# A change to a kernel

A Trainium2 kernel in raw Bass. Each change is traced through the code before it is run; then its result is given, and at the end why.

## The inputs

From the reference program:

~~~python
D_MODEL = 1024
BATCH = 1
SEQ = 256
DEPTH = 2
HEAD_DIM = 64
RET_HEADS = (3 * D_MODEL // 8) // HEAD_DIM
MOBA_HEADS = (3 * D_MODEL // 8) // HEAD_DIM
CONV_GROUPS = (D_MODEL // 4) // HEAD_DIM
RET_WIDTH = RET_HEADS * HEAD_DIM
MOBA_WIDTH = MOBA_HEADS * HEAD_DIM
CONV_WIDTH = CONV_GROUPS * HEAD_DIM
MIX_WIDTH = RET_WIDTH + MOBA_WIDTH + CONV_WIDTH
IN_WIDTH = 4 * RET_WIDTH + 3 * MOBA_WIDTH + 2 * CONV_WIDTH
D_FF = ((8 * D_MODEL // 3 + 255) // 256) * 256
RET_CHUNK = 256
RET_ROT_BASE = 10000.0
MOBA_BLOCK = 256
MOBA_TOPK = 3
MOBA_QBLOCK = 128
ROPE_THETA = 500000.0
ROPE_DIMS = HEAD_DIM // 4
CONV_KERNEL = 31
FFN_RES_WEIGHT = 0.5
EPS = 1e-6
PAD_MULT = 256
ROPE_DIM = HEAD_DIM // 4
Q_BLOCK = 128
NEG_INF = -1e30
RMS_EPS = 1e-6
NSA_HEADS = 4
NSA_CMP_LEN = 32
NSA_CMP_STRIDE = 16
NSA_CMP_HIDDEN = 128
NSA_SEL_LEN = 64
NSA_SEL_TOPK = 16
NSA_WINDOW = 512
NSA_FORCE_SCORE = 1e4
DIL_PATTERNS = ((128, 1), (512, 4), (2048, 16))
DIL_HEADS_PER_GROUP = 2
def setup_inputs(seed=0):
    out = dict(first_inputs(seed))
    for name, value in second_inputs(seed + 1).items():
        if name != "x":
            out[name + "_2"] = value
    return out
def setup_inputs(seed=0):
    import zlib
    import numpy as np
    out = dict(_drawn_inputs(seed))
    spreads = {}
    factors = {'ffn1_norm': 3.795,
     'conv_b': 2.842,
     'conv_ln_g': 5.642,
     'conv_ln_b': 6.081,
     'ffn2_norm': 5.314,
     'final_norm': 2.775,
     'norm_g_2': 3.057,
     'nsa_cmp_pe_2': 7.726}
    for name, (base, spread) in spreads.items():
        noise = np.random.default_rng([zlib.crc32(name.encode()), seed]).standard_normal(out[name].shape)
        drawn = base * np.exp(spread * noise) if base else spread * noise
        out[name] = jnp.asarray(drawn.astype(out[name].dtype))
    for name, factor in factors.items():
        out[name] = (out[name] * factor).astype(out[name].dtype)
    return out
~~~

## The kernel

This version passes the check below. Parts that the changes do not touch are left out, as marked.

~~~python
import concourse.bass as bass
from concourse import mybir
import numpy as np
from contextlib import ExitStack
F32 = mybir.dt.float32
F32R = mybir.dt.float32r
I32 = mybir.dt.int32
ALU = mybir.AluOpType
ACT = mybir.ActivationFunctionType
AX = mybir.AxisListType
P = 128
D = 1024
FF = 2816
S = 256
NEG = -1e30
EPS = 1e-6
# ... lines 17 to 19 left out
    at, out = 0, {}
# ... lines 21 to 24 left out
def constants():
# ... lines 26 to 72 left out
    c[:, cols["phalf"][0]] = -0.5
    c[:, cols["phalf"][0] + 1] = np.pi / 2
    return c
NR = 4
NH = 6
FFN_DEPTH, MIX_DEPTH = (3, 0), (4, 1)
TAIL = 3
# ... lines 80 to 85 stand in the diff
           for i in (range(4, 6) if gate else range(4))]
SUBS = ["f1", "m", "f2"] * 2 + ["F1", "M", "F2"] * 2
WO_TILES = ((3, 4), (5, 0), (6, 7), (1, 2))
WO_SEQ = ((0, 1), (0, 0), (1, 0), (1, 1), (2, 0), (3, 0), (2, 1), (3, 1))
# ... lines 90 to 96 left out
class Weights:
    def __init__(self, A):
        self.A, self.units, self.ada_at = A, [], 0
        ada = [0] * 3 + ADA_BY
        for si, kind in enumerate(SUBS):
# ... lines 102 to 107 left out
            elif kind in ("F1", "F2"):
                b = int(kind[1]) - 1
                W = A["ffn_w_in_2"][l, b]
# ... lines 111 to 124 left out
        self.landed, sums = [], [0] * NR
# ... lines 126 to 128 left out
    def gemm(self, label, W, K, *cols):
        w = sum(n for _, n in cols)
        for k0 in range(0, K, 4):
            n, at, src = min(4, K - k0), 0, []
# ... lines 133 to 136 left out
    def ada(self, upto, a, b):
        n = upto - self.ada_at
        for m in range(n):
            q, half = divmod(self.ada_at, 2)
            s, i = ADA_SEQ[q]
            l, j = divmod(s, 3)
            W = self.A["ada_w_2"][l]
            self.units.insert(a + (b - a) * (2 * m + 1) // (2 * n) + m, dict(
                kind="a", label=None, nk=4, w=512, q=q, half=half,
                src=[(wview(W, 4 * half, 4, (6 * j + i) * 512, 512), 0, 512)]))
# ... lines 147 to 158 left out
    def mix1(self, l):
        A = self.A
        for n in ORDER1:
            self.gemm(n, A["w_in"][l], 8, L1CH[n])
        W = A["w_out"][l]
# ... lines 164 to 167 left out
    def mix2(self, l, ada):
        A = self.A
        W = A["mix_w_in_2"][l]
# ... lines 171 to 178 left out
        W = A["mix_w_out_2"][l]
        for two in (((0, 0, 4),), ((1, 0, 2), (0, 4, 2)), ((0, 6, 2), (1, 2, 2)), ((1, 4, 4),)):
# ... lines 181 to 186 left out
class Memory:
    def __init__(self, nc, ctx):
        self.nc, self.top, self.end = nc, (nc.sbuf_base + 63) // 64 * 64, 0
# ... lines 190 to 194 left out
        self.ident, self.ones, self.tri, self.phalf = C("ident"), C("ones"), C("tri"), C("phalf")
# ... lines 196 to 203 left out
        sb, at = self.sb, self.at
# ... lines 205 to 208 left out
        self.raw = [sb(f"raw{i}", [P, 2048]) for i in range(NR)]
        self.wh = [sb(f"wh{i}", [P, 1024], F32R) for i in range(NH)]
        self.wl = [sb(f"wl{i}", [P, 1024], F32R) for i in range(NH)]
# ... lines 212 to 219 left out
        self.gaB = [sb(f"gaB{i}", [P, D]) for i in range(2)]
# ... lines 221 to 224 left out
        self.ssq = sb("ssq", [P, 8])
        self.ms = sb("ms", [P, 8])
        self.rr = sb("rr", [P, 4])
# ... lines 228 to 233 left out
        self.xg = at("xg", [P, 2, D], F32, self.top)
# ... lines 235 to 237 left out
        self.junk = sb("junk", [P, 512])
# ... lines 239 to 282 left out
        self.rows1 = at("rows1", [P, 128], F32, rows)
# ... lines 284 to 291 left out
        self.two = [ctx.enter_context(nc.psum_tensor(n, [P, 1024], F32)) for n in ("ps01", "ps23", "s45", "ps67")]
        self.s45 = self.two[2]
        self.ps = [self.two[b // 2][:, 512 * (b % 2):512 * (b % 2) + 512] for b in range(8)]
# ... lines 295 to 302 left out
        self.end = max(self.end, self.top)
        return t
class Sem:
    def __init__(self, handle, engine):
        self.handle, self.engine, self.n, self.at = handle, engine, 0, {}
class Landed:
    def __init__(self, handle):
        self.handle, self.engine, self.n = handle, None, 0
class Signals:
    def __init__(self, sem):
        self.sub, self.turned, self.prod = (Sem(sem(n), "PE") for n in ("s_sub", "s_turned", "s_prod"))
        self.hi, self.act = (Sem(sem(n), "ACT") for n in ("s_hi", "s_act"))
# ... lines 315 to 320 stand in the diff
            Landed(sem(n)) for n in ("s_cst0", "s_cst", "s_rows1", "s_rows2", "s_misc", "s_foxb", "s_gain", "s_out"))
        self.w1 = [Landed(sem(f"s_w1{i}")) for i in range(2)]
class Quiet:
# ... lines 324 to 331 left out
class Order:
    engine = None
    def __init__(self, k, e, count):
# ... lines 335 to 337 left out
        self.sub_of, self.lo_at, self.later = {}, {}, []
        self.free = [None] * 8
        self.tbank, self.ring4 = 6, 0
        self.reduces, self.reduced, self.ada, self.to_split = [], -1, {}, []
        self.xr = {(t, h): (self.s.x[t], 16) for t in range(2) for h in range(2)}
        self.sq, self.junk, self.rr_at = {}, None, None
        self.x_hi, self.x_lo, self.v_at = {}, {}, {}
# ... lines 345 to 347 left out
        self.rt_free, self.gab_free, self.col_free = None, [None, None], [None, None, None]
        self.jobs, self.posts = [], []
        self.foxb_free, self.x_sum = None, None
        self.set_up, self.transfers = False, 0
        self.half = None
        self.rows_scaled = None
        self.depth = FFN_DEPTH
    def new(self, sem, name):
        self.ids[name] = self.ids.get(name, 0) + 1
        return sem, (name, self.ids[name])
    def wait_ge(self, *events):
        for ev in events:
            if ev is None or self.count:
                continue
            sem, key = ev
            if sem.engine is None:
                value, at, who = key, key, sem
            else:
                (value, at), who = sem.at[key], sem.engine
            if self.seen.get(who, 0) < at:
                self.e.wait_ge(sem.handle, value)
                self.seen[who] = at
    def then_inc(self, ins, event):
        sem, key = event
        ins.then_inc(sem.handle, 1)
        self.place += 1
        if self.count:
            assert key not in sem.at, key
            sem.n += 1
            sem.at[key] = (sem.n, self.place)
    def take(self, label, lowered=True):
# ... lines 379 to 384 left out
        hs, nk, un = self.sub_of[j]
        assert un["label"] == label, (un["label"], label)
        return j, hs, nk, un["w"]
    def ahead(self, n=None, behind=None):
        n = self.depth[0] if n is None else n
        behind = self.depth[1] if behind is None else behind
        while self.wsub < self.taken + n and self.made < len(self.k.w.subs):
            w = self.wsub
            self.make()
            if len(self.later) > behind:
                self.lower()
            if self.wsub > w:
                self.split_sums()
        while len(self.later) > behind:
            self.lower()
    def make(self):
        subs = self.k.w.subs
        u, k0, nk = subs[self.made]
        un = self.k.w.units[u]
        self.made += 1
        last = k0 + nk == un["nk"]
# ... lines 406 to 415 left out
        for k in range(k0, k0 + nk):
            kk = 4 * un["half"] + k
# ... lines 418 to 434 left out
        j, u, k0, nk, w, last = self.later.pop(0)
# ... lines 436 to 475 left out
        self.free[b] = (self.s.vec, ("modsum", q)) if i in (2, 3) else done
# ... lines 477 to 491 left out
    def gemm_sub(self, label, banks, X, kpos, K, ready):
        j, hs, nk, w = self.take(label)
# ... lines 494 to 496 left out
    def sub(self, j, hs, nk, w, banks, X, kpos, K, ready):
# ... lines 498 to 505 left out
        self.free[b] = (self.s.vec, ("cols2", "cols3", "posf")[i])
# ... lines 507 to 516 left out
    def square(self, t, h):
        done = self.new(self.s.act, "sq")
        self.square_part(t, h, done)
        self.sq[t, h] = self.junk = done
# ... lines 521 to 525 left out
        self.rr_at = done
# ... lines 527 to 534 left out
    def prep_turn(self, h, bb):
        p = self.prep_new(h, bb)
        self.turn_x(h, p, range(2))
        return p
    def turn_x(self, h, p, rows):
        pass
    def prep_hi(self, p, nx):
        for k, b, tk in p:
            done = self.new(self.s.act, "xh")
            self.x_hi_plain(k, b, tk, nx, done)
            self.x_hi[k] = self.x_hi[k + 1] = done
    def x_hi_plain(self, k, b, tk, nx, done):
        pass
    def prep_lo(self, p, nx):
        for k, b, tk in p:
            done = self.new(self.s.vec, "xl")
            self.x_lo_plain(k, b, nx, self.x_hi[k], done)
            self.free[b] = self.x_lo[k] = self.x_lo[k + 1] = done
# ... lines 553 to 566 stand in the diff
        self.turn_x(0, p0, range(2))
        self.turn_x(1, p1, (1,))
        self.prep_hi(p0 + p1, nx)
        self.prep_lo(p0 + p1, nx)
        self.square(1, 1)
        self.row_scale()
    def normed(self, t, nx):
        if nx[0] == "mod":
            self.row_scale(t, 1)
# ... lines 576 to 582 stand in the diff
            summed, self.rr_at = self.new(self.s.vec, "ms"), self.new(self.s.pow, "rr")
            self.scale_two(t, summed, self.rr_at)
    def gain_x(self, n, t, h):
        self.xg_at[t, h] = self.new(self.s.vec, "xg")
        self.gain_x_part(n, t, h, self.xg_at[t, h])
        if t and h:
            self.gab_free[1 - n] = self.xg_at[t, h]
# ... lines 590 to 599 left out
    def last_norm(self, t):
        pass
# ... lines 602 to 609 left out
    def turn_scaled(self, s, t, at, two=False):
# ... lines 611 to 624 left out
        self.free[b] = (self.s.act if p < 2 else self.s.vec, ("v", s, t, p))
# ... lines 626 to 645 left out
    def skewed(self, label, banks):
        nx, add_1, late = self.half
# ... lines 648 to 650 left out
        b0, b1 = self.next_t(), self.next_t()
        two = nx[0] == "final"
# ... lines 653 to 710 left out
    def add_x(self, t, h, b, tok, ga, between=lambda: None):
        done = self.new(self.s.vec, "x")
        if isinstance(ga, tuple):
            gained = self.new(self.s.vec, "gained")
            self.gain_part(t, h, b, tok, ga[0], gained)
            tok = gained
            self.gab_free[ga[0] % 2] = gained
        between()
        self.add_part(t, h, b, tok, ga, done)
        self.free[b] = self.xr[t, h] = done
    def gain_part(self, t, h, b, tok, s, done):
        pass
    def add_part(self, t, h, b, tok, ga, done):
        pass
    def into_x(self, label, banks2, X, K, ready, ga, nx, hook, start=None, td=None):
        plain, turned, p = nx[0] == "plain", False, None
        for h in range(2):
            b, k = start[h] if start else (banks2(), 0)
            end = K if h == 0 else max(k, K - (4 if plain else 2 * TAIL))
            while k < end:
                n, td = self.gemm_sub(label, b, X, k, K, ready)
                k += n
                hook(h, k)
                if h == 1 and k == 4 and plain:
                    self.prep(0, nx)
                    turned = True
            if h == 0:
                b0 = b
                if isinstance(ga, tuple):
                    self.need_ada(ga[0], 6)
# ... lines 741 to 755 left out
        two = [self.take(label) for _ in range((K - k) // 2)]
        self.ahead(NH - TAIL if not plain else 3, 0)
        first, last = (self.s.prod, ("tail", two[0][0])), (self.s.sub, two[-1][0])
        self.x_sum = last
        self.tail(0, two, b[0], X, k, K, ready)
        if plain and not turned:
            p = self.prep_turn(0, {0: self.next_t()})
        self.add_x(0, 1, b[0], first, ga)
        if p:
            self.prep_hi(p, nx)
        if nx[0] == "final":
            self.gain_x(nx[1], 0, 1)
        self.square(0, 1)
        if nx[0] == "final" and nx[2] is not None:
# ... lines 770 to 776 stand in the diff
                self.prep_lo(p, nx)
            self.leave(nx, b0)
            return
        self.normed(0, nx)
        def add_1(between=lambda: None):
            self.add_x(1, 1, b[1], last, ga, between)
# ... lines 783 to 793 stand in the diff
        self.depth = FFN_DEPTH
        def banks():
            b = (ring[0] % 6, (ring[0] + 1) % 6)
            ring[0] += 2
            return b
        def whole(label, b):
            k = 0
            while k < 8:
                n, td = self.gemm_sub(label, b, self.k.X, k, 8, self.XW)
# ... lines 803 to 854 left out
    def gate(self, t, b, w, tg, rs, done):
# ... lines 856 to 867 left out
    def attention(self, groups, fill, last, short=False):
# ... lines 869 to 956 left out
        self.free[7] = group.done = tl
# ... lines 958 to 967 left out
        st.need, st.rdy, st.gate, st.vw = (), None, None, list(vw)
# ... lines 969 to 971 left out
    def post(self, f, lag=LAG):
        self.posts.append((self.taken + lag, f))
# ... lines 974 to 992 left out
        self.free[b] = tl
# ... lines 994 to 996 left out
    def turn_heads(self, z, nb, dst, after, scale=1.0):
        out = []
        for b0 in range(0, nb, 2):
# ... lines 1000 to 1025 left out
    def heads_out(self, dst, zi, after, scale=1.0):
# ... lines 1027 to 1058 left out
            def post():
                b = self.next_t()
                tk, tp = self.new(s.turned, "u"), self.new(s.act, "u")
                self.turn_u(b, u[1], tk, tp)
                self.zt_free[1] = tk
                self.free[b] = tp
                conv["tok"] = [tp, tp]
# ... lines 1066 to 1070 left out
                def post():
                    rdy[n] = self.heads_out(m.qk[n], zi, r)
# ... lines 1073 to 1127 left out
        normed = (s.act, ("normed", l))
# ... lines 1129 to 1144 left out
        last = [None]
# ... lines 1146 to 1222 left out
    def mix2(self, l, a, nx):
# ... lines 1224 to 1238 left out
        def n1_done(b, tk):
# ... lines 1240 to 1248 left out
            def post():
                rdy["qn"], tkq = self.turn_heads(lambda i, t: z[:, t, i * P:(i + 1) * P], 2, m.qn, [rdy["ro"]])
                self.zt_free[0] = tkq
                for j, b in enumerate((self.next_t(), 4, 5, self.next_t())):
                    tk, kdr[j] = self.new(s.turned, "kd"), self.new(s.act, "kd")
                    self.turn_kd(l, j, b, tk, kdr[j])
# ... lines 1255 to 1262 stand in the diff
                r = self.heads_in(b, tk, zi, rot, False)
                def post():
                    rdy[n] = self.heads_out(m.qk[n], zi, r)
                self.post(post)
# ... lines 1267 to 1274 left out
        def fv_done(b, tk):
# ... lines 1276 to 1282 left out
            def post():
                self.fox_sums(l, 6, self.zt_free[0])
                self.free[6] = (s.vec, ("fa", l, 2))
# ... lines 1286 to 1335 left out
        self.free[b] = (s.vec, ("vbd", l, 3))
# ... lines 1337 to 1346 left out
        self.free[6] = (s.act, ("cmppT", l))
# ... lines 1348 to 1408 left out
        banks = [(2 - last_b[0], 3 - last_b[0]), last_b, (4, 5)]
# ... lines 1410 to 1424 left out
        ready = lambda k: (yt[k // 2], None)
# ... lines 1426 to 1473 left out
        self.free[5], self.junk = (self.s.vec, "cols1"), (self.s.act, "tables")
# ... lines 1475 to 1489 left out
    def store(self, t):
        pass
    def stored(self):
        pass
class Tensor(Order):
    engine = "PE"
    def transpose(self, out, src):
# ... lines 1497 to 1504 stand in the diff
        self.wait_ge(self.free[b], (s.rows2, 112))
        if i == 0:
            self.then_inc(self.transpose(m.ps[b][:, 0:128], m.rows2[:, :]), (s.turned, "rows2"))
# ... lines 1508 to 1512 left out
    def sub(self, j, hs, nk, w, banks, X, kpos, K, ready):
        m, s, e = self.m, self.s, self.e
        for k in range(nk):
            kk = kpos + k
            hi, lo = m.wh[hs][:, k * w:(k + 1) * w], m.wl[hs][:, k * w:(k + 1) * w]
            x_hi, x_lo = ready(kk)
            for t in range(2):
                o = m.ps[banks[t]][:, 0:w]
                self.wait_ge(self.lo_at[j], x_hi, self.free[banks[t]] if kk == 0 else None)
                e.matmul(o, X[0](kk, t), hi, start=kk == 0, stop=False)
                e.matmul(o, X[0](kk, t), lo, start=False, stop=False)
                self.wait_ge(x_lo)
                ins = e.matmul(o, X[1](kk, t), hi, start=False, stop=kk == K - 1)
        self.then_inc(ins, (s.sub, j))
    def tail(self, t, two, b, X, k, K, ready):
        m, s, e = self.m, self.s, self.e
        o, kk = m.ps[b], k
        for j, hs, nk, w in two:
            for i in range(nk):
                hi, lo = m.wh[hs][:, i * w:(i + 1) * w], m.wl[hs][:, i * w:(i + 1) * w]
                x_hi, x_lo = ready(kk)
                self.wait_ge(self.lo_at[j], x_hi, x_lo, self.free[b] if kk == 0 else None)
                e.matmul(o, X[0](kk, t), hi, start=kk == 0, stop=False)
                e.matmul(o, X[0](kk, t), lo, start=False, stop=False)
                ins = e.matmul(o, X[1](kk, t), hi, start=False, stop=kk == K - 1)
                kk += 1
            if t:
# ... lines 1540 to 1545 stand in the diff
        e.matmul(m.ps[b], m.onesr[:, :], m.ach[:, :], start=True, stop=False)
        self.then_inc(e.matmul(m.ps[b], m.onesr[:, :], m.acl[:, :], start=False, stop=True), (s.prod, ("red", q)))
    def turn_mod(self, q, b):
        m, s = self.m, self.s
# ... lines 1550 to 1552 left out
        self.then_inc(ins, (s.prod, ("red", q)))
    def turn_x(self, h, p, rows):
        m = self.m
        for t in rows:
            for k, b, tk in p:
                self.wait_ge(self.xr[t, h], self.free[b])
# ... lines 1559 to 1573 left out
        m, e, X = self.m, self.e, self.k.X
        o = m.ps[b]
        self.wait_ge(self.free[b])
        for i, (j, hs, nk, w) in enumerate(js):
# ... lines 1578 to 1584 left out
    def first_wl(self, js, b, x, i):
        m, e, X = self.m, self.e, self.k.X
        j, hs, nk, w = js[i]
# ... lines 1588 to 1591 left out
    def first_lo(self, js, b, s, which, end):
        m, e, X = self.m, self.e, self.k.X
        for i in which:
            j, hs, nk, w = js[i]
# ... lines 1596 to 1600 left out
        m, s, e, X = self.m, self.s, self.e, self.k.X
        o = m.ps[b]
        self.wait_ge(self.free[b])
        for i, (j, hs, nk, w) in enumerate(js):
# ... lines 1605 to 1723 left out
        ins = e.matmul(m.ps[b][0:76, 128:256], m.lf12[:, 1, :], m.tri[:, 0:P], start=False, stop=True)
# ... lines 1725 to 1749 left out
        ins = e.matmul(m.ps[b][:, 64:128], m.ptT[0][:, 256:384], m.w2d[:, l, 2, :], start=True, stop=True)
        self.then_inc(ins, (s.prod, ("kv", l)))
    def cmp_scores(self, l, qn):
        m = self.m
        for h in (0, 2, 1, 3):
            lo, b = 64 * (h % 2), 4 + h % 2
# ... lines 1756 to 1760 left out
        self.then_inc(ins, (self.s.prod, ("cmps", l)))
    def cmp_turn_p(self, l):
# ... lines 1763 to 1765 left out
        self.then_inc(self.transpose(m.ps[6][:, P:S], m.pt[0][:, P:S]), (self.s.turned, ("cmpp", l)))
    def branch(self, j, hs, nk, kpos, banks, yb):
        m, s, e, X = self.m, self.s, self.e, self.k.branches
        for k in range(nk):
            kk = kpos + k
            bi, ki = BR[kk]
            kn = (2, 1, 3)[bi]
            hi, lo = m.wh[hs][:, k * 512:(k + 1) * 512], m.wl[hs][:, k * 512:(k + 1) * 512]
            for t in range(2):
                b, c = banks[bi][t], slice(t * P, (t + 1) * P)
                self.wait_ge(self.lo_at[j], yb[kk], self.free[b] if ki == 0 else None)
                e.matmul(m.ps[b], X[0][kk][:, c], hi, start=ki == 0, stop=False)
                e.matmul(m.ps[b], X[0][kk][:, c], lo, start=False, stop=False)
                ins = e.matmul(m.ps[b], X[1][kk][:, c], hi, start=False, stop=ki == kn - 1)
        self.then_inc(ins, (s.sub, j))
class Scalar(Order):
    engine = "ACT"
    def begin(self):
        k, m, s, e = self.k, self.m, self.s, self.e
# ... lines 1785 to 1790 stand in the diff
        m, s, e = self.m, self.s, self.e
        self.wait_ge((s.vec, "cols1"))
        self.then_inc(e.activation(m.condT[:, :], m.cols1[:, 96:104], ACT.Silu), (s.act, "condT"))
        self.wait_ge((s.vec, "angle"))
        e.activation(m.sin1[:, :, :], m.an[0][:, :, :], ACT.Sin)
        self.wait_ge((s.vec, "angabs"), (s.cst, 16))
        self.then_inc(e.activation(m.cos1[:, :, :], m.an[2][:, :, :], ACT.Sin, scale=-1.0, bias=m.phalf[:, 1:2]),
                      (s.act, "cos1"))
# ... lines 1799 to 1805 stand in the diff
        m, s = self.m, self.s
        self.wait_ge((s.vec, ("mac", q, 7)), (s.prod, ("red", q - 1)) if q else None)
        self.then_inc(self.e.activation(m.ach[:, :], m.acc[q % 2][:, :], ACT.Copy), (s.act, ("ach", q)))
    def keep_mod(self, q, s, i, b, done):
# ... lines 1810 to 1813 left out
        self.wait_ge((self.s.prod, ("red", q)), self.gab_free[s % 2])
        self.then_inc(self.e.activation(m.gaB[s % 2][:, o:o + 512], m.ps[b], ACT.Copy,
                                        scale=1.0 if s % 3 == 1 else 0.5), done)
    def square_part(self, t, h, done):
        m = self.m
        self.wait_ge(self.xr[t, h], self.junk)
        self.then_inc(self.e.activation(m.junk[:, :], m.x[:, t, h * 512:(h + 1) * 512], ACT.Square, scale=1.0 / 32,
                                        accum_out=m.ssq[:, 2 * h + t:2 * h + t + 1]), done)
    def square_g_part(self, t, h, done):
        m = self.m
        self.wait_ge(self.xg_at[t, h], self.junk)
        self.then_inc(self.e.activation(m.junk[:, :], m.xg[:, t, h * 512:(h + 1) * 512], ACT.Square, scale=1.0 / 32,
                                        accum_out=m.ssq[:, 4 + 2 * h + t:5 + 2 * h + t]), done)
# ... lines 1827 to 1837 stand in the diff
        for kk in range(2):
            ins = self.e.activation(m.xh[:, k + kk, :], m.ps[b][:, kk * 256:(kk + 1) * 256], ACT.Copy, scale=nx[1](k + kk))
        self.then_inc(ins, done)
    def shifted(self, out, s, k, ps):
        m = self.m
        return self.e.activation(out, ps, ACT.Identity, scale=m.Gc[s % 3][:, k:k + 1], bias=m.shc[s % 3][:, k:k + 1])
    def shifted_v_part(self, s, t, p, b, o, tk):
# ... lines 1845 to 1847 left out
        self.wait_ge(tk, self.ada[s][3])
# ... lines 1849 to 1851 left out
    def shifted_hi_part(self, s, t, p, b, o, tk):
        m, c = self.m, slice(t * P, (t + 1) * P)
        if p < 2:
            self.wait_ge(tk, self.ada[s][3])
# ... lines 1856 to 1862 left out
    def gate(self, t, b, w, tg, rs, done):
        m = self.m
        self.wait_ge(tg, self.sg_free[t], self.rr_at if rs else None)
# ... lines 1866 to 1875 left out
    def score_part(self, st):
        m = self.m
        for sgm in st.segs:
            t, d = sgm["t"], m.pt[st.i][:, sgm["o"]:sgm["o"] + sgm["w"]]
            self.wait_ge(sgm["least"])
            self.then_inc(self.e.activation(d, d, ACT.Exp, bias=st.sm[:, t:t + 1], scale=-1.0,
                                            accum_out=st.sm[:, 4 + t:5 + t]), sgm["exp"])
# ... lines 1883 to 1885 left out
        ins = self.e.activation(m.ptT[st.i][:, st.po + r0 * P:st.po + (r0 + n) * P], m.ps[b][:, 0:n * P], ACT.Copy)
# ... lines 1887 to 1899 left out
    def y_part(self, k, after, pos, dst, b, tk, th, tl):
        hi = self.k.halves[dst][0][:, pos:pos + len(k), :].rearrange("p k s -> p (k s)")
# ... lines 1902 to 1905 left out
        ins = self.e.activation(dst[:, b0:b0 + n, :].rearrange("p k s -> p (k s)"), self.m.ps[b][:, 0:n * 256], ACT.Copy,
                                scale=scale)
# ... lines 1908 to 1926 left out
        ins = self.e.activation(m.upad[:, :, 30:286], m.ps[b].rearrange("p (c s) -> p c s", c=2), ACT.Copy)
# ... lines 1928 to 1970 left out
        self.then_inc(e.activation(ab, ab, ACT.Exp, scale=-1.0), (s.act, ("fexp", l)))
# ... lines 1972 to 1988 left out
        self.then_inc(self.e.activation(p15, p15, ACT.Exp, scale=0.125), (self.s.act, ("cmpe", l)))
# ... lines 1990 to 1997 left out
class Vector(Order):
    engine = "DVE"
    def own(self, ins, name):
        ev = self.new(self.s.vec, "own " + name)
        self.then_inc(ins, ev)
        return ev
# ... lines 2004 to 2028 left out
        ins = e.tensor_scalar(a1, a0, float(np.float32(1 / (2 * np.pi))), magic, ALU.mult, ALU.add)
        self.wait_ge(self.own(ins, "turns"))
        ins = e.tensor_scalar(a1, a1, -magic, None, ALU.add)
# ... lines 2032 to 2046 left out
    def split_lo(self, j, u, k0, nk, w):
        m, s = self.m, self.s
        n = nk * w
        hi = m.wh[j % NH][:, 0:n].bitcast(F32)
        self.wait_ge((s.hi, j))
        ins = self.e.tensor_tensor(m.wl[j % NH][:, 0:n], m.raw[u % NR][:, k0 * w:k0 * w + n], hi, ALU.subtract)
# ... lines 2053 to 2058 left out
        ins = self.e.scalar_tensor_tensor(out=a, in0=m.raw[u % NR][:, k * 512:k * 512 + 512], scalar=m.condT[:, kk:kk + 1],
                                          in1=a if kk else m.bt[q % 2][:, :], op0=ALU.mult, op1=ALU.add)
# ... lines 2061 to 2066 left out
    def keep_mod(self, q, s, i, b, done):
# ... lines 2068 to 2073 left out
        if i < 2:
            self.wait_ge(self.col_free[s % 3])
            self.then_inc(e.tensor_reduce(m.shc[s % 3][:, o:o + 4], v, AX.X, ALU.add), done)
            return
        self.then_inc(e.tensor_reduce(m.ms[:, 4:8], v, AX.X, ALU.add), (self.s.vec, ("modsum", q)))
        self.wait_ge((self.s.vec, ("modsum", q)), self.col_free[s % 3])
        g = m.cols1[:, 48 + 8 * s + o:48 + 8 * s + o + 4]
        self.then_inc(e.scalar_tensor_tensor(out=m.Gc[s % 3][:, o:o + 4], in0=m.ms[:, 4:8], scalar=1.0, in1=g,
                                             op0=ALU.add, op1=ALU.mult), done)
    def scale_part(self, t, n, summed, done):
        m, e = self.m, self.e
        self.wait_ge(*[self.sq[i, h] for i in range(t, t + n) for h in range(2)])
        self.then_inc(e.scalar_tensor_tensor(out=m.ms[:, t:t + n], in0=m.ssq[:, t:t + n], scalar=EPS,
                                             in1=m.ssq[:, 2 + t:2 + t + n], op0=ALU.add, op1=ALU.add), summed)
    def x_lo_plain(self, k, b, nx, hi, done):
        m = self.m
        self.wait_ge(hi)
        for kk in range(2):
# ... lines 2092 to 2095 left out
    def gain_x_part(self, n, t, h, done):
        m, c = self.m, slice(512 * h, 512 * h + 512)
        self.wait_ge(self.xr[t, h], (self.s.gain, 16 * (n + 1)), self.hb_free.get(4), self.hb_free.get(5))
        self.then_inc(self.e.tensor_tensor(m.xg[:, t, c], m.x[:, t, c], m.gaB[1 - n][:, c], ALU.mult), done)
    def scale_two(self, t, summed, done):
        m, e = self.m, self.e
        a, b, q = m.ms[:, t:t + 1], m.ms[:, 2 + t:3 + t], m.ssq
        self.wait_ge(*[self.sq[t, h] for h in range(2)])
        ins = e.scalar_tensor_tensor(out=a, in0=q[:, t:t + 1], scalar=EPS, in1=q[:, 2 + t:3 + t], op0=ALU.add, op1=ALU.add)
        self.wait_ge(self.own(ins, "ms"), self.sqg[t, 0])
# ... lines 2106 to 2117 stand in the diff
        self.then_inc(self.e.tensor_scalar(m.x[:, t, :], m.xg[:, t, :], m.rr[:, t:t + 1], None, ALU.mult), done)
    def scale_rows(self, s, t, h, two):
        m, c = self.m, slice(512 * h, 512 * h + 512)
        x, there = (m.xg, self.xg_at) if two else (m.x, self.xr)
        r = m.rr[:, 2 + t:3 + t] if two else m.rr[:, t:t + 1]
        self.wait_ge(self.rr_at, there[t, h])
        ins = self.e.tensor_scalar(self.scaled_to(two)[:, t, c], x[:, t, c], r, None, ALU.mult)
        self.then_inc(ins, (self.s.vec, ("xs", s, t, h)))
    def shifted_v_part(self, s, t, p, b, o, tk):
# ... lines 2127 to 2129 left out
        self.wait_ge(tk, self.ada[s][3])
# ... lines 2131 to 2135 left out
    def shifted_lo_part(self, s, t, p):
        m, e, c = self.m, self.e, slice(t * P, (t + 1) * P)
        self.wait_ge((self.s.act if p < 2 else self.s.vec, ("v", s, t, p)), self.shh(s, t, 2 * p + 1))
        v, hi, lo = (a[:, 2 * p:2 * p + 2, c] for a in (m.vT, m.xh, m.xl))
        self.then_inc(e.tensor_tensor(lo, v, hi.bitcast(F32), ALU.subtract), (self.s.vec, ("shl", s, t, p)))
    def gain_part(self, t, h, b, tok, s, done):
        m = self.m
        self.wait_ge(tok, self.ada[s][4 + h])
        self.then_inc(self.e.tensor_tensor(m.ps[b], m.ps[b], m.gaB[s % 2][:, h * 512:(h + 1) * 512], ALU.mult), done)
# ... lines 2145 to 2164 left out
    def h_part(self, c, i, b, tk, th, tl):
        m = self.m
        k = 4 * c + i
        hi, lo = (a[:, k:k + 2, :].rearrange("p k s -> p (k s)") for a in (m.hTh, m.hTl))
# ... lines 2169 to 2199 left out
        hi, lo = group.out
# ... lines 2201 to 2203 left out
        hi, lo = (a[:, pos:pos + len(k), :].rearrange("p k s -> p (k s)") for a in self.k.halves[dst])
# ... lines 2205 to 2231 left out
        a, src = m.cacc[:, c, :], m.upad[:, c, k:k + 256]
# ... lines 2233 to 2282 left out
        ins = e.tensor_reduce(sm0.rearrange("p (t h) -> p t h", t=2), q.rearrange("p t (h e) -> p t h e", e=64), AX.X, ALU.add)
# ... lines 2284 to 2291 left out
        ins = e.tensor_tensor(g, g, y, ALU.mult)
        self.wait_ge(self.own(ins, "gated"), (s.pow, ("retrr", l, j)))
        ins = e.tensor_tensor(q.rearrange("p t (h e) -> p t h e", e=64), g.rearrange("p t (h e) -> p t h e", e=64),
                              sm2.rearrange("p (t h) -> p t h", t=2).unsqueeze(3).broadcast_to([P, 2, 2, 64]), ALU.mult)
# ... lines 2296 to 2300 left out
        for j, src in enumerate((z[:, :, 256:320], z[:, :, 320:384], z[:, :, 384:448], z1[:, :, 0:64])):
# ... lines 2302 to 2314 left out
        ins = e.tensor_scalar(lf, lf, 0.0, None, ALU.min)
        both = [a.unsqueeze(2).broadcast_to([P, 2, 2, 6]) for a in (lf, ab)]
# ... lines 2317 to 2370 left out
    def cmp_softmax(self, l, gates):
# ... lines 2372 to 2379 left out
        self.wait_ge(self.own(e.tensor_scalar(dn, dn, 1e-30, None, ALU.max), "cmp"))
        self.wait_ge(self.own(e.reciprocal(dn, dn), "cmp"), gates)
        gv = m.ng[:, :, :].rearrange("p t (h c) -> p t h c", c=3)[:, :, :, 0]
        self.wait_ge(self.own(e.tensor_tensor(db, db, gv, ALU.mult), "cmp"))
# ... lines 2384 to 2386 left out
    def merge(self, l, hf, bi, b, tk, gate):
# ... lines 2388 to 2391 left out
        self.wait_ge(tk, *gate)
        self.then_inc(e.tensor_tensor(g[bi], m.two[b // 2][:, :].rearrange("p (t c) -> p t c", t=2), g[bi], ALU.mult), done)
# ... lines 2394 to 2396 left out
        elif bi == 2:
            self.wait_ge(done)
            self.then_inc(e.tensor_tensor(g[0], g[0], g[2], ALU.add), (s.vec, ("merged", l, hf)))
class Pool(Order):
    engine = "POOL"
    def split_lo_pool(self, j, u, k0, nk, w):
        m, s = self.m, self.s
        n = nk * w
        hi = m.wh[j % NH][:, 0:n].bitcast(F32)
        self.wait_ge((s.hi, j), self.rows_scaled)
        ins = self.e.tensor_tensor(m.wl[j % NH][:, 0:n], m.raw[u % NR][:, k0 * w:k0 * w + n], hi, ALU.subtract)
        self.then_inc(ins, (s.plo, j))
    def scale_part(self, t, n, summed, done):
        m = self.m
# ... lines 2411 to 2416 stand in the diff
        rr, ms = (a[:, 0:4].rearrange("p (n t) -> p t n", t=2)[:, t, :] for a in (m.rr, m.ms))
        self.then_inc(self.e.tensor_tensor(rr, ms, m.phalf[:, 0:1].broadcast_to([P, 2]), ALU.pow), done)
    def conv_norm(self, l, i):
        m, s = self.m, self.s
        if i == 3:
            self.wait_ge((s.vec, ("cn", l, 3)))
            ins = self.e.tensor_tensor(m.small[:, 120:128], m.small[:, 112:120], m.phalf[:, 0:1].broadcast_to([P, 8]), ALU.pow)
            self.then_inc(ins, (s.pow, ("convrr", l)))
    def ret_sum(self, l, j):
# ... lines 2426 to 2428 left out
        ins = self.e.tensor_tensor(sm2, sm1, m.phalf[:, 0:1].broadcast_to([P, 4]), ALU.pow)
        self.then_inc(ins, (s.pow, ("retrr", l, j)))
class Sync(Order):
    engine = "SP"
# ... lines 2433 to 2443 stand in the diff
        if i < 4:
            l, c = divmod(i, 2)
            e.dma_start(m.rows2[31 * i:31 * i + 31, :], A["conv_w"][l, :, c * P:(c + 1) * P]).then_inc(s.rows2.handle, 16)
        elif i == 4:
            e.dma_start(m.rows2[124:128, :], A["conv_b"].rearrange("l (c p) -> (l c) p", p=P)).then_inc(s.rows2.handle, 16)
        elif i == 5:
            src = A["nsa_cmp_pe_2"].rearrange("l v (j b) d -> (l v j) (b d)", b=2)
            e.dma_start(m.rows3[0:64, :], src).then_inc(s.rows2.handle, 16)
        elif i == 6:
            e.dma_start(m.posi[0:2, :], A["positions"].rearrange("a (t p) -> (a t) p", p=P)).then_inc(s.rows2.handle, 16)
        elif i == 7:
            e.dma_start(m.cst[:, 258:], A["cst"][:, 258:]).then_inc(s.cst.handle, 16)
        else:
            l, n = divmod(i - 8, 5)
            if n < 3:
                dst, src = m.w2d[:, l, n, :], A["nsa_cmp_w2_2"][l, n // 2]
            else:
                dst, src = m.lngb[:, l, n - 3, :], A[("conv_ln_g", "conv_ln_b")[n - 3]][l].partition_broadcast(P)
            e.dma_start(dst, src).then_inc(s.misc.handle, 16)
# ... lines 2463 to 2465 left out
    def load(self, u, *after):
        units = self.k.w.units
# ... lines 2468 to 2470 left out
        view = self.m.raw[u % NR][:, 0:un["nk"] * un["w"]].rearrange("p (k n) -> p k n", n=un["w"])
        self.wait_ge(*after)
        for piece in un["src"]:
            src, c0, w = piece[:3]
            k0, k1 = piece[3:] if len(piece) > 3 else (0, un["nk"])
            self.e.dma_start(view[:, k0:k1, c0:c0 + w], src).then_inc(self.s.raw[u % NR].handle, 16)
    def bias_row(self, q, after):
# ... lines 2478 to 2483 left out
        src = self.k.A["ada_b_2"][l:l + 1, o:o + 512]
        self.e.dma_start(self.m.bt[q % 2][0:1, :], src).then_inc(self.s.bias[q % 2].handle, 16)
    def fox_forget(self, l, after):
        self.wait_ge(self.foxb_free)
        src = self.k.A["fox_f_bias_2"][l].partition_broadcast(P)
        self.e.dma_start(self.m.small[:, 208:214], src).then_inc(self.s.foxb.handle, 16)
    def load_w1(self, l, after):
        self.wait_ge(after)
        for kv in range(2):
            dst = self.m.w1b[kv][:, :].rearrange("p (j n) -> p j n", n=128)
            src = self.k.A["nsa_cmp_w1_2"][l, kv].rearrange("(j p) n -> p j n", p=P)
            self.e.dma_start(dst, src).then_inc(self.s.w1[kv].handle, 16)
    def load_gain(self, n):
        self.wait_ge(self.gab_free[0] if n else None)
# ... lines 2498 to 2503 stand in the diff
            self.e.dma_start(self.k.out[0, t * P:(t + 1) * P, c], self.m.x[:, t, c]).then_inc(self.s.out.handle, 16)
    def stored(self):
        self.wait_ge((self.s.out, 64), (self.s.misc, 160), (self.s.bias[0], 16 * 18), (self.s.bias[1], 16 * 18))
class Kernel:
    def __init__(self, nc, ctx, A, out):
        self.A, self.out = A, out
# ... lines 2510 to 2513 left out
        self.X, self.Y, self.Y1, self.H = (self.parts(*self.halves[n]) for n in ("x", "y", "y1", "h"))
# ... lines 2515 to 2522 left out
        for engine in (Tensor, Scalar, Vector, Pool, Sync):
# ... lines 2524 to 2545 left out
def kernel(**inputs):
# ... lines 2547 to 2549 left out
    arrays, A = {}, {}
    given = {n: np.ascontiguousarray(inputs[n]) for n in _INS}
    given["cst"] = constants()
    for name, a in given.items():
        arrays[f"in_{name}"] = a
        A[name] = nc.dram_tensor(f"in_{name}", a.shape, mybir.dt.from_np(a.dtype), kind="ExternalInput").ap()
# ... lines 2556 to 2559 left out
~~~

## The check

Each version is built for the chip and then run in the instruction-level simulator with its race detector on. The run must end, and the outputs must be finite and agree with the reference within bounds. A version can fail by a data race, a semaphore race, a deadlock, NaN or inf, wrong values, a read of memory that it has not written, or a refusal by the build. The simulator fills memory that was never written with NaN and refuses most reads of bytes that still belong to an earlier tile.

## Change 1, to the kernel above

~~~diff
--- before.py
+++ after.py
@@ -80,6 +80,7 @@
 AGE = 3
 FK = 4
 LAG = 3
+LAST = 640
 ORDER1 = ("c", "mq", "mk", "mv", "rq", "rk", "rv", "rg")
 ADA_BY = [14, 14, 27, 40, 40, 54, 68, 68, 72]
 ADA_SEQ = [(s, i) for s, gate in ((0, 0), (1, 0), (0, 1), (2, 0), (1, 1), (3, 0), (2, 1), (4, 0), (3, 1), (5, 0), (4, 1), (5, 1))
@@ -315,6 +316,7 @@
         self.lo, self.vec = (Sem(sem(n), "DVE") for n in ("s_lo", "s_vec"))
         self.pow, self.plo = (Sem(sem(n), "POOL") for n in ("s_pow", "s_plo"))
         self.raw = [Landed(sem(f"s_raw{i}")) for i in range(NR)]
+        self.first = Landed(sem("s_first"))
         self.bias = [Landed(sem(f"s_bias{i}")) for i in range(2)]
         self.x = [Landed(sem(f"s_x{i}")) for i in range(2)]
         self.cst0, self.cst, self.rows1, self.rows2, self.misc, self.foxb, self.gain, self.out = (
@@ -553,14 +555,20 @@
     def x_lo_plain(self, k, b, nx, hi, done):
         pass
     def enter(self, nx):
-        for n, p in enumerate(self.prep_turn(0, {0: 6, 1: 7}) + self.prep_turn(1, {0: 2, 1: 3})):
+        first = self.prep_turn(0, {0: 6, 1: 7})
+        self.turn_cols()
+        for n, p in enumerate(first + self.prep_turn(1, {0: 2, 1: 3})):
+            self.ahead(n, 0)
+            if n == 0:
+                self.ahead(1, 0)
             self.prep_hi([p], nx)
             self.prep_lo([p], nx)
-            self.ahead(min(n + 1, 3), 0)
         for h in range(2):
             for t in range(2):
                 self.square(t, h)
         self.row_scale()
+    def turn_cols(self):
+        pass
     def leave(self, nx, bb):
         p0, p1 = self.prep_new(0, {1: self.next_t()}), self.prep_new(1, dict(enumerate(bb)))
         self.turn_x(1, p1, (0,))
@@ -576,7 +584,7 @@
         elif nx[2] is None:
             self.row_scale(t, 1)
             for h in range(2):
-                self.xr[t, h] = (self.s.vec if t and h == 0 else self.s.act, ("final", t, h))
+                self.xr[t, h] = (self.s.act, ("final", t, h))
             self.last_norm(t)
             self.store(t)
         else:
@@ -770,7 +778,10 @@
             self.square_g(0, 1)
         if late:
             self.add_x(1, 0, b0[1], td, ga)
-        self.tail(1, two, b[1], X, k, K, ready)
+        if nx[-1] is None:
+            self.tail_halves(two, b[1], X, k, K, ready)
+        else:
+            self.tail(1, two, b[1], X, k, K, ready)
         if plain:
             self.add_x(1, 1, b[1], last, ga)
             if p:
@@ -783,11 +794,21 @@
         if nx[-1] is not None:
             self.half = nx, add_1, late
             return
-        add_1()
-        self.gain_x(nx[1], 1, 1)
-        self.square(1, 1)
-        self.normed(1, nx)
+        for c in range(2):
+            self.last_quarter(c, b[1], ga[0])
+        self.last_scale()
+        self.xr[1, 0], self.xr[1, 1] = (self.s.vec, "last 0"), (self.s.act, "last 1")
+        self.last_row()
+        self.store(1)
     def tail(self, t, two, b, X, k, K, ready):
+        pass
+    def tail_halves(self, two, b, X, k, K, ready):
+        pass
+    def last_quarter(self, c, b, s):
+        pass
+    def last_scale(self):
+        pass
+    def last_row(self):
         pass
     def ffn(self, label, s, nx):
         ring = [0]
@@ -1255,8 +1276,10 @@
                     self.free[b] = kdr[j]
                 self.pt_free = [tk, tk]
                 self.cmp_blocks(l, kdr)
+            self.post(post)
+            def post_dq():
                 rdy["dq"], self.zt_free[1] = self.turn_heads(lambda i, t: z1[:, t, (i + 1) * P:(i + 2) * P], 3, m.qk["dq"], [rq])
-            self.post(post)
+            self.post(post_dq, LAG + 1)
         rope2 = (m.cos2, m.sin2, 8, cst)
         def q_done(n, zi, rot):
             def done(b, tk):
@@ -1497,8 +1520,10 @@
         n = src.shape[0]
         return self.e.transpose(out, src, self.m.ident[0:n, 0:n])
     def begin(self):
+        self.wait_ge((self.s.cst0, 16))
+    def turn_cols(self):
         m, s = self.m, self.s
-        self.wait_ge((s.cst0, 16), (s.rows1, 80))
+        self.wait_ge((s.rows1, 80))
         self.then_inc(self.transpose(m.ps[5][:, 0:104], m.rows1[0:104, :]), (s.turned, "rows1"))
     def setup_part(self, i, b):
         m, s = self.m, self.s
@@ -1540,6 +1565,24 @@
                 self.then_inc(ins, (s.sub, j))
         if t == 0:
             self.then_inc(ins, (s.prod, ("tail", two[0][0])))
+    def tail_halves(self, two, b, X, k, K, ready):
+        m, s, e = self.m, self.s, self.e
+        for c in range(2):
+            o, kk = m.ps[b][:, 256 * c:256 * c + 256], k
+            for j, hs, nk, w in two:
+                for i in range(nk):
+                    at = i * w + 256 * c
+                    hi, lo = m.wh[hs][:, at:at + 256], m.wl[hs][:, at:at + 256]
+                    x_hi, x_lo = ready(kk)
+                    self.wait_ge(self.lo_at[j], x_hi, x_lo)
+                    e.matmul(o, X[0](kk, 1), hi, start=False, stop=False, skip_group_check=c == 1)
+                    e.matmul(o, X[0](kk, 1), lo, start=False, stop=False, skip_group_check=c == 1)
+                    ins = e.matmul(o, X[1](kk, 1), hi, start=False, stop=kk == K - 1, skip_group_check=c == 1)
+                    kk += 1
+                if c:
+                    self.then_inc(ins, (s.sub, j))
+            if c == 0:
+                self.then_inc(ins, (s.prod, "half"))
     def sum_mod(self, q, b):
         m, s, e = self.m, self.s, self.e
         self.wait_ge((s.vec, ("acl", q)), self.free[b])
@@ -1785,6 +1828,7 @@
         e.dma_start(m.cst[:, 0:258], k.A["cst"][:, 0:258]).then_inc(s.cst0.handle, 16)
         for i, n in enumerate(("ffn1_norm", "mix_norm", "ffn2_norm")):
             e.dma_start(m.rows1[16 * i:16 * i + 16, :], k.A[n].rearrange("l (k p) -> (l k) p", p=P)).then_inc(s.rows1.handle, 16)
+        e.dma_start(m.rows1[96:104, :], k.A["c_2"].rearrange("a (k p) -> (a k) p", p=P)).then_inc(s.rows1.handle, 16)
         self.wait_ge((s.vec, "blank"))
         self.then_inc(e.activation(m.junk[:, 1:2], m.junk[:, 0:1], ACT.Copy), (s.act, "tables"))
     def angles(self):
@@ -1799,7 +1843,8 @@
     def split_hi(self, j, u, k0, nk, w):
         m, s = self.m, self.s
         n = nk * w
-        self.wait_ge((s.raw[u % NR], self.k.w.landed[u]), (s.sub, j - NH) if j >= NH else None)
+        landed = (s.raw[u % NR], self.k.w.landed[u]) if j else (s.first, 16)
+        self.wait_ge(landed, (s.sub, j - NH) if j >= NH else None)
         ins = self.e.activation(m.wh[j % NH][:, 0:n], m.raw[u % NR][:, k0 * w:k0 * w + n], ACT.Copy)
         self.then_inc(ins, (s.hi, j))
     def split_acc(self, q):
@@ -1827,11 +1872,25 @@
     def last_norm(self, t):
         m = self.m
         self.wait_ge(self.rr_at)
-        for h in (1,) if t else (0, 1):
+        for h in range(2):
             c = slice(512 * h, 512 * h + 512)
             self.wait_ge(self.xg_at[t, h])
             self.then_inc(self.e.activation(m.x[:, t, c], m.xg[:, t, c], ACT.Copy, scale=m.rr[:, t:t + 1]),
                           (self.s.act, ("final", t, h)))
+    def last_quarter(self, c, b, s):
+        m = self.m
+        self.wait_ge((self.s.vec, ("last x", c)), self.junk)
+        self.junk = (self.s.act, ("last square", c))
+        self.then_inc(self.e.activation(m.junk[:, 0:256], m.x[:, 1, 512 + 256 * c:768 + 256 * c], ACT.Square, scale=1.0 / 32,
+                                        accum_out=m.ssq[:, 3 + c:4 + c]), self.junk)
+    def last_row(self):
+        m, s = self.m, self.s
+        self.wait_ge((s.pow, "last"), (s.vec, ("last gained", 1)))
+        self.then_inc(self.e.activation(m.x[:, 1, LAST:D], m.xg[:, 1, LAST:D], ACT.Copy, scale=m.rr[:, 1:2]), (s.act, "last 1"))
+    def store(self, t):
+        if t:
+            self.wait_ge(self.xr[1, 1])
+            self.e.dma_start(self.k.out[0, P:S, LAST:D], self.m.x[:, 1, LAST:D]).then_inc(self.s.out.handle, 16)
     def x_hi_plain(self, k, b, tk, nx, done):
         m = self.m
         self.wait_ge(tk, (self.s.vec, "cols1"))
@@ -2106,12 +2165,27 @@
         ins = e.scalar_tensor_tensor(out=b, in0=a, scalar=EPS, in1=q[:, 4 + t:5 + t], op0=ALU.mult, op1=ALU.add)
         self.wait_ge(self.own(ins, "ms"), self.sqg[t, 1])
         self.then_inc(e.tensor_tensor(b, b, q[:, 6 + t:7 + t], ALU.add), summed)
-    def last_norm(self, t):
-        m = self.m
-        if t:
-            self.wait_ge(self.rr_at)
-            self.then_inc(self.e.tensor_scalar(m.x[:, t, 0:512], m.xg[:, t, 0:512], m.rr[:, t:t + 1], None, ALU.mult),
-                          (self.s.vec, ("final", t, 0)))
+    def last_quarter(self, c, b, s):
+        m, e = self.m, self.e
+        at = slice(512 + 256 * c, 768 + 256 * c)
+        ps, x = m.ps[b][:, 256 * c:256 * c + 256], m.x[:, 1, at]
+        self.wait_ge(self.x_sum if c else (self.s.prod, "half"), self.ada[s][5])
+        ins = e.tensor_tensor(ps, ps, m.gaB[s % 2][:, at], ALU.mult)
+        self.wait_ge(self.own(ins, "last gate"))
+        self.then_inc(e.tensor_tensor(x, ps, x, ALU.add), (self.s.vec, ("last x", c)))
+        self.wait_ge((self.s.vec, ("last x", c)), (self.s.gain, 32))
+        self.then_inc(e.tensor_tensor(m.xg[:, 1, at], x, m.gaB[0][:, at], ALU.mult), (self.s.vec, ("last gained", c)))
+    def last_scale(self):
+        m, e, q = self.m, self.e, self.m.ssq
+        ms = m.ms[:, 1:2]
+        self.wait_ge(self.sq[1, 0], (self.s.act, ("last square", 0)))
+        ins = e.scalar_tensor_tensor(out=ms, in0=q[:, 1:2], scalar=EPS, in1=q[:, 3:4], op0=ALU.add, op1=ALU.add)
+        self.wait_ge(self.own(ins, "ms"), (self.s.act, ("last square", 1)))
+        self.then_inc(e.tensor_tensor(ms, ms, q[:, 4:5], ALU.add), (self.s.vec, "last ms"))
+    def last_row(self):
+        m, s = self.m, self.s
+        self.wait_ge((s.pow, "last"))
+        self.then_inc(self.e.tensor_scalar(m.x[:, 1, 0:LAST], m.xg[:, 1, 0:LAST], m.rr[:, 1:2], None, ALU.mult), (s.vec, "last 0"))
     def between_part(self, t, done):
         m = self.m
         self.wait_ge(self.rr_at)
@@ -2411,6 +2485,10 @@
         self.wait_ge(summed, (self.s.cst0, 16))
         ins = self.e.tensor_tensor(m.rr[:, t:t + n], m.ms[:, t:t + n], m.phalf[:, 0:1].broadcast_to([P, n]), ALU.pow)
         self.then_inc(ins, done)
+    def last_scale(self):
+        m, s = self.m, self.s
+        self.wait_ge((s.vec, "last ms"))
+        self.then_inc(self.e.tensor_tensor(m.rr[:, 1:2], m.ms[:, 1:2], m.phalf[:, 0:1], ALU.pow), (s.pow, "last"))
     def scale_two(self, t, summed, done):
         m = self.m
         self.wait_ge(summed, (self.s.cst0, 16))
@@ -2433,11 +2511,14 @@
     def begin(self):
         k, m, s, e = self.k, self.m, self.s, self.e
         A = k.A
+        e.dma_start(m.rows1[48:96, :], A["norm_g_2"].rearrange("l s (k p) -> (l s k) p", p=P)).then_inc(s.rows1.handle, 16)
         for t in range(2):
             e.dma_start(m.x[:, t, :], A["x"][0, t * P:(t + 1) * P, :]).then_inc(s.x[t].handle, 16)
-        e.dma_start(m.rows1[48:96, :], A["norm_g_2"].rearrange("l s (k p) -> (l s k) p", p=P)).then_inc(s.rows1.handle, 16)
-        e.dma_start(m.rows1[96:104, :], A["c_2"].rearrange("a (k p) -> (a k) p", p=P)).then_inc(s.rows1.handle, 16)
-        for u in range(NR):
+        src = k.w.units[0]["src"][0][0]
+        view = m.raw[0][:, :].rearrange("p (k n) -> p k n", n=512)
+        e.dma_start(view[:, 0:2, :], src[:, 0:2, :]).then_inc(s.first.handle, 16)
+        e.dma_start(view[:, 2:4, :], src[:, 2:4, :]).then_inc(s.raw[0].handle, 16)
+        for u in range(1, NR):
             self.load(u, None)
     def setup_load(self, i):
         m, s, e, A = self.m, self.s, self.e, self.k.A
@@ -2498,6 +2579,10 @@
         src = self.k.A["final_norm_g_2" if n else "final_norm"].partition_broadcast(P)
         self.e.dma_start(self.m.gaB[1 - n][:, :], src).then_inc(self.s.gain.handle, 16)
     def store(self, t):
+        if t:
+            self.wait_ge(self.xr[1, 0])
+            self.e.dma_start(self.k.out[0, P:S, 0:LAST], self.m.x[:, 1, 0:LAST]).then_inc(self.s.out.handle, 16)
+            return
         for h in range(2):
             c = slice(512 * h, 512 * h + 512)
             self.wait_ge(self.xr[t, h])
~~~

### Trace

1. The hunks in order.
- `LAST = 640`: split column of the last row block.
- `self.first`: new DMA semaphore.
- `enter`: `turn_cols` between the two `prep_turn` calls (banks 6, 7, 2, 3); `ahead` moved before `prep_hi`.
- `normed`: final events all on `act`.
- `into_x`: `tail_halves` when `nx[-1] is None`; the ending becomes `last_quarter`, `last_scale`, `last_row`, `store(1)`.
- `mix2`: `post_dq` split off at `LAG + 1`; `zt_free[1]`, `rdy["dq"]`.
- Tensor `begin`/`turn_cols`: the `rows1` transpose into `ps[5]` moves.
- Tensor `tail_halves`: bank `b[1]` in two 256-column halves; events `(prod,"half")`, `(sub, j)`.
- Scalar: `c_2` DMA, `split_hi` wait for j = 0, `last_norm`, `last_quarter` (`ssq` columns 3, 4), `last_row`, `store`.
- Vector: `last_quarter` (reads and writes `ps[b]`), `last_scale`, `last_row`.
- Pool: `last_scale`, `rr[:, 1:2]`.
- Sync: load order, unit 0 split over `first` and `raw[0]`, `store(1)` of columns 0:640.

2. `rows1` count. Scalar issues three norm DMAs plus `c_2`, 4 × 16 = 64. Sync issues `norm_g_2`, 16. The total is 80, which matches `(s.rows1, 80)`. Only the full count passes, so the two issuing engines do not matter.

3. Unit 0. Before the change `load(0)` issued one DMA per piece on `raw[0]`. Now `view[:, 0:2, :]` adds 16 to `first` and `view[:, 2:4, :]` adds 16 to `raw[0]`.
- `wh` is [P, 1024], so with w = 512 a sub holds nk = 2: j = 0 reads raw columns 0:1024, exactly the `first` DMA.
- The sub with k0 = 2 waits `(raw[0], landed[0])`, which is 16 if unit 0 has one piece. The computation of `landed` is left out.
- `split_lo` for j = 0 waits `(s.hi, 0)`, which follows `first`.
The printed lines agree with each other.

4. `enter`. Does moving `ahead` first close a cycle? The calls run `ahead(0)`, `ahead(1)`, then `ahead(1)`, `ahead(2)`, `ahead(3)`. On ACT `split_hi(0)` now precedes `x_hi_plain`; it waits only on a DMA, since j < NH. `x_hi_plain` waits `(vec,"cols1")`, which needs the `rows1` transpose. On PE that transpose follows `turn_x(0, ...)`, whose waits are `xr` (the x DMA) and `free[6]`, `free[7]`, initially None. `ps[5]` is none of 6, 7, 2, 3. No wait points back at a later instruction of its own engine in the printed lines.

5. `post_dq`. The `dq` turn is posted at `taken + 4` instead of `taken + 3`. The readers of `rdy["dq"]` and `zt_free[1]`, and the next writer of `z1`, are left out.

6. Which call reaches `tail_halves`. `normed` tests `nx[2] is None` for the last norm, and the code after `if nx[-1] is not None: ... return` is the final ending. So `tail_halves` runs in the last FFN's `into_x`, with K = 2816/128 = 22. For h = 1, `end = max(k, K - 2 * TAIL)` = 16. `two` then holds (22 − 16)/2 = 3 subs with nk = 2 and w = 512. Bank `b[1]` already holds the sum over kk = 0..15 from `sub`, so `start=False` accumulates correctly, and dropping the `free[b]` wait is harmless since kk ≠ 0.

7. The PE loop.
- c = 0: `o = m.ps[b][:, 0:256]`, kk = 16..21, 18 matmuls, `at = i*512`. The last carries `(s.prod, "half")`.
- c = 1: `o = m.ps[b][:, 256:512]`, kk = 16..21, 18 matmuls, `at = i*512 + 256`, increments `(s.sub, j)` after each sub.
The only wait in the c = 1 pass is `self.wait_ge(self.lo_at[j], x_hi, x_lo)`, all already met in c = 0, so `seen` suppresses them. `self.ps[b]` is 512 fp32 columns, one 2 KiB bank, so both halves lie in one bank on all 128 partitions.

8. The Vector side. For c = 0: `self.wait_ge(self.x_sum if c else (self.s.prod, "half"), self.ada[s][5])`, then `e.tensor_tensor(ps, ps, m.gaB[s % 2][:, at], ALU.mult)` reads and writes `m.ps[b][:, 0:256]`, and the next instruction reads it again. Is anything holding these apart from the PE's c = 1 writes into columns 256:512 of the same bank?
- Vector for c = 0 waits only on `"half"` and an old `ada` event. It waits on `x_sum = (sub, two[-1][0])` only at c = 1.
- Earlier Vector work (`add_x(0, 1, ...)`, `gain_x`, `add_x(1, 0, ...)`, the sum in `normed(0)`) waits on `(prod, ("tail", ...))`, earlier subs and ACT squares. None of these follows the c = 1 pass.
- PE waits on no Vector event between the halves.
The Trainium skill, "PSUM — Partial Sum Buffer", states that two engines on one bank and quadrant at once collide even at disjoint columns, raising `PSUM_COLLISION`, and that PSUM must be guarded by bank and quadrant, not by address. The removed `add_1()` waited on `last`, the end of all PE writes into `b[1]`; that wait is gone for the first quarter. The Vector read and write of bank `b[1]` and 18 PE writes into it are unordered.

9. Accumulation flags in the halves. The c = 0 pass ends with `stop=True`; c = 1 continues with `start=False` and `skip_group_check`. The same skill page states that the last-matmul flag has no effect on hardware and that Vector writes leave the written-bits alone. Columns 256:512 therefore still accumulate. Reading `ps` as both `in0` and output uses one PSUM input, which is allowed.

10. `ssq` columns. `square_part` uses column 2h + t: `sq[1,0]` is column 1, and row 0 uses 0 and 2. `last_quarter` writes 3 and 4. Column 4 was last written by `square_g_part(0, 0)` in the earlier final norm, long before. `last_scale` adds columns 1, 3, 4 and EPS after waits on `sq[1,0]` and both `"last square"` events, so the mean is complete. Whether `square(1, 0)` precedes it lies in omitted lines.

11. `last_row` and the stores.
- Vector writes `x[:, 1, 0:640]` after `(pow,"last")`, which follows `"last ms"` and so both ACT squares that read x 512:1024.
- ACT writes `x[:, 1, 640:1024]` after the same event and `("last gained", 1)`.
- Vector reads `xg[:, 1, 512:640]`, which it wrote at `("last gained", 0)`; it later waited on its own `"last gate"` of c = 1, which covers that earlier instruction on its in-order queue.
- `gain_x(nx[1], 1, 1)` is removed along with its `hb_free` waits and the `gab_free` update; nothing loads `gaB` afterwards.
- `out` gets 2 × 16 from `store(0)`, 16 from Sync and 16 from Scalar: 64, matching `stored`.

12. Weighing. Steps 2 to 4 and 9 to 11 close on printed lines, apart from the omitted parts noted; step 5 cannot be decided. Step 8 finds a missing order that exists on every schedule: no semaphore separates Vector's access to `m.ps[b][:, 0:256]` from the PE writes to `m.ps[b][:, 256:512]` in the same bank. A detector that tracks only bytes would let this through, as the columns are disjoint. The forecast is a PSUM bank conflict in the last FFN, reported as a data race.

Verdict before the run: it fails with a data race (chance of passing: 17 in 100).

### Result

The version failed with a data race.

~~~text
PsumBankConflict: PSUM bank conflict (core 0): DVE READ(ps01) and the earlier PE WRITE(ps01) both use PSUM bank 1, partitions 0-31, and nothing orders them: the earlier instruction is PE instruction #10314 and engine DVE is only synchronized with PE instructions through #10296.
Prior Instruction I-19958 :  PE Matmult out=[dt.float32@ps01_set+768:[[1024, 128], [1, 256]]] in=[dt.float32r@wh1_58_set+768:[[1024, 128], [1, 256]], dt.float32r@hTl_92_set+5504:[[5632, 128], [1, 128]]] start_tensor_calc=False stop_tensor_calc=True tile_size=(128, 128) tile_position=(0, 0)  update:S[s_sub]++1
Current Instruction I-8417 : DVE TensorTensor wait:S[s_prod]>=115 out=[dt.float32@ps01_set+512:[[1024, 128], [1, 256]]] in=[dt.float32@ps01_set+512:[[1024, 128], [1, 256]], dt.float32@gaB1_78_set+512:[[1024, 128], [1, 256]]] op=AluOpType.mult  update:S[s_vec]++1
~~~

## Trying a fix

Step 8 found it: DVE's mult on +512 waits only for s_prod>=115, so covers PE through #10296; I-19958, PE #10314, 18 matmuls later, writes +768 in bank 1. The first quarter must wait for x_sum, because both halves accumulate in one bank.

~~~diff
--- before.py
+++ after.py
@@ -2170,5 +2170,5 @@
         at = slice(512 + 256 * c, 768 + 256 * c)
         ps, x = m.ps[b][:, 256 * c:256 * c + 256], m.x[:, 1, at]
-        self.wait_ge(self.x_sum if c else (self.s.prod, "half"), self.ada[s][5])
+        self.wait_ge(self.x_sum, self.ada[s][5])
         ins = e.tensor_tensor(ps, ps, m.gaB[s % 2][:, at], ALU.mult)
         self.wait_ge(self.own(ins, "last gate"))
~~~

x_sum is the increment on the last matmul of the second half, so both quarters' Vector accesses follow every PE write to the bank. The removed add_1() waited at the same place for the same event, and PE needs nothing from these Vector instructions, so no cycle should arise. The quarter squares and split stores stay. The risk is a second fault hidden behind this one, in xg, ssq or the stores, whose printed waits look complete. Chance of passing: 88 in 100.

The patched version passed the check.

The pass confirms that waiting for `x_sum` before the first quarter orders both engines on the bank; the patched version was not run on a chip. The patch cures the fault but gives up the overlap of Vector's first quarter with PE's second half, and leaves `(s.prod, "half")` without a printed waiter. The "must wait" of the try is stricter than the rule: PE's second half could instead wait for Vector's first-quarter accesses, or each half could have a bank of its own. Separate banks would need more than a change in `tail_halves`, since `sub` has already put the sums over kk = 0..15 of both halves into `b[1]`, and `last_quarter` reads both from there.

## Why change 1 failed

The Trainium skill, "PSUM — Partial Sum Buffer", gives the rule: two engines must be ordered per bank and quadrant, even on disjoint columns. Before the change, `add_1()` waited on `last`, the end of PE's writes into `b[1]`.

On a chip, by that page, overlapping accesses raise a collision error and can read wrong data or drop writes (not run).

The trace in hindsight. The forecast was right, and by the real cause. Step 8 decided it, and the counts of steps 6 and 7 agree with the gap in the message. The message settles the doubt of step 12: the detector tracks banks, not only bytes. Steps 3, 5 and 10 rested on left-out lines (`landed`, the readers of `rdy["dq"]`, `square(1, 0)`), and step 6 inferred the caller of `tail_halves` from the `nx` tests. The patched version passed, so none of these held a second fault that the check finds.

To carry over. When a matmul output is split by columns so that another engine can start on the first part early, check whether the parts share a 2 KiB PSUM bank. If they do, the other engine's accesses and the later PE writes to that bank, in the same quadrants, must be ordered: the early reader waits for the last PE write, or PE waits for the reader before its next write. Otherwise each part needs its own bank.
